# A change to a kernel

A Trainium2 kernel in raw Bass. Each change is traced through the code before it is run; then its result is given, and at the end why.

## The inputs

From the reference program:

~~~python
D_MODEL = 1024
BATCH = 1
SEQ = 512
DEPTH = 2
DEC_BATCH = 8
DEC_SEQ = 16
PAST_LEN = 1024
CHUNK = 64
N_META = 16
Q_BLOCK = 128
EPS = 1e-6
MLA_HEADS = 8
QK_NOPE = 64
QK_ROPE = 32
V_HEAD = 64
Q_LORA = 256
KV_LORA = 128
ROPE_THETA = 10000.0
HG_HEADS = 4
HG_DK = 128
HG_DV = 128
D_FF = 2816
CONV_W = 3
MLA_WIDTH = MLA_HEADS * V_HEAD
HG_KW = HG_HEADS * HG_DK
HG_WIDTH = HG_HEADS * HG_DV
MIX_WIDTH = MLA_WIDTH + HG_WIDTH
IN_WIDTH = Q_LORA + KV_LORA + QK_ROPE + 2 * HG_KW + 2 * HG_WIDTH
kernel_name = 'hymba_mla_hgrn2_convglu_stream_step'
_drawn_inputs = setup_inputs
def setup_inputs(seed: int = 0) -> dict:
    key = jax.random.key(seed)
    ks = jax.random.split(key, 26)
    f32 = jnp.float32
    def nrm(k, shape, scale=1.0):
        return jax.random.normal(k, shape, f32) * scale
    def gain(k, shape):
        return 1.0 + 0.05 * jax.random.normal(k, shape, f32)
    return {
        'x_prompt': nrm(ks[0], (BATCH, SEQ, D_MODEL)),
        'x_sample': nrm(ks[1], (DEC_BATCH, DEC_SEQ, D_MODEL)),
        'cache_kv_latent': nrm(ks[2], (DEPTH, DEC_BATCH, PAST_LEN, KV_LORA)),
        'cache_k_rope': nrm(ks[3], (DEPTH, DEC_BATCH, PAST_LEN, QK_ROPE)),
        'state_hgrn': nrm(ks[4], (DEPTH, DEC_BATCH, HG_HEADS, HG_DK, HG_DV), 0.5),
        'state_ffn_conv': nrm(ks[5], (DEPTH, DEC_BATCH, CONV_W - 1, D_FF)),
        'meta_tokens': nrm(ks[6], (N_META, D_MODEL)),
        'w_in': nrm(ks[7], (DEPTH, D_MODEL, IN_WIDTH), D_MODEL ** -0.5),
        'norm_mix_pre': gain(ks[8], (DEPTH, D_MODEL)),
        'norm_mix_post': gain(ks[9], (DEPTH, D_MODEL)),
        'q_norm': gain(ks[10], (DEPTH, Q_LORA)),
        'kv_norm': gain(ks[11], (DEPTH, KV_LORA)),
        'w_uq': nrm(ks[12], (DEPTH, Q_LORA, MLA_HEADS * (QK_NOPE + QK_ROPE)), Q_LORA ** -0.5),
        'w_uk': nrm(ks[13], (DEPTH, KV_LORA, MLA_HEADS, QK_NOPE), KV_LORA ** -0.5),
        'w_uv': nrm(ks[14], (DEPTH, KV_LORA, MLA_HEADS, V_HEAD), KV_LORA ** -0.5),
        'hg_lower_bounds': 1.0 + 0.1 * jax.random.normal(ks[15], (DEPTH, HG_KW), f32),
        'hg_out_norm': gain(ks[16], (DEPTH, HG_DV)),
        'w_out': nrm(ks[17], (DEPTH, MIX_WIDTH, D_MODEL), MIX_WIDTH ** -0.5),
        'norm_ffn_pre': gain(ks[18], (DEPTH, D_MODEL)),
        'norm_ffn_post': gain(ks[19], (DEPTH, D_MODEL)),
        'w_ffn_up': nrm(ks[20], (DEPTH, D_MODEL, 2 * D_FF), D_MODEL ** -0.5),
        'ffn_conv_w': nrm(ks[21], (DEPTH, CONV_W, D_FF), CONV_W ** -0.5),
        'ffn_conv_b': nrm(ks[22], (DEPTH, D_FF), 0.01),
        'w_ffn_down': nrm(ks[23], (DEPTH, D_FF, D_MODEL), D_FF ** -0.5),
        'final_norm': gain(ks[24], (D_MODEL,)),
    }
def setup_inputs(seed=0):
    import zlib
    import numpy as np
    out = dict(_drawn_inputs(seed))
    spreads = {}
    factors = {'q_norm': 4.356, 'ffn_conv_b': 6.862}
    for name, (base, spread) in spreads.items():
        noise = np.random.default_rng([zlib.crc32(name.encode()), seed]).standard_normal(out[name].shape)
        drawn = base * np.exp(spread * noise) if base else spread * noise
        out[name] = __import__('jax').numpy.asarray(drawn.astype(out[name].dtype))
    for name, factor in factors.items():
        out[name] = (out[name] * factor).astype(out[name].dtype)
    return out
~~~

## The kernel

This version passes the check below. Parts that the changes do not touch are left out, as marked.

~~~python
from contextlib import ExitStack
import numpy as np
import concourse.bass as bass
from concourse import mybir
F32 = mybir.dt.float32
F32R = mybir.dt.float32r
U8 = mybir.dt.uint8
BF16 = mybir.dt.bfloat16
ALU = mybir.AluOpType
ACT = mybir.ActivationFunctionType
AX_X = mybir.AxisListType.X
P = 128
# ... lines 13 to 19 left out
PT = META + SEQ
T = PT + SAMP
HALF = T // 2
PAST = 1024
PC = PAST // P
CH = 64
HM, NOPE, ROPE, VH = 8, 64, 32, 64
QL, KL = 256, 128
HG = 4
FF = 2816
KF = FF // P
FH = KF // 2
EPS = 1e-6
SCALE = float(NOPE + ROPE) ** -0.5
BIG = float(2.0 ** 100)
EXT = PT + 2 + DB * (DT + 2)
LEVELS = [64, 32, 16, 8, 4, 2, 1, 0]
MASK_AT = [0, 64, 128, 192, 520, 848, 1176, 1504, 1648]
W_PIECE = 1024
W_HALF = W_PIECE // 2
N_IN, N_UQ, N_OUT = 20, 2, KD
P_UQ = N_IN
P_OUT = P_UQ + N_UQ
P_UP = P_OUT + N_OUT
S_UP = [P_UP, P_UP + 2 * FH + FH]
# ... lines 45 to 51 stand in the diff
KH = KD // 2
PRODUCTS = 7
B11, B21, T2, T3, T1, T4, B22 = range(PRODUCTS)
LATE = {B11: 1, B21: 0, T2: 1, T3: 0, T1: 0, T4: 1, B22: 0}
PAIRS = (B11, T2, T4)
def group_of(c):
    return next(q for q, (c0, c1) in enumerate(GROUPS) if c0 <= c < c1)
U_PROD, U_PASS, P_CHUNK, P_PASS = {}, {}, {}, {}
_u = _p = P_UP + 2 * NPL
for _q, (_c0, _c1) in enumerate(GROUPS):
    for _c in range(max(_c0, NPL), _c1):
        U_PROD[_c], P_CHUNK[_c] = _u, _p
        _u, _p = _u + PRODUCTS, _p + 2
    U_PASS[_q], P_PASS[_q] = _u, _p
    _u, _p = _u + _c1 - _c0, _p + _c1 - _c0
UNITS_L, PIECES = _u, _p
T_HG = 0
T_LAT = T_HG + 4 * HG
T_UQ = T_LAT + 4
Q_NOPE = {2: (0, 1), 3: (2, 3), 6: (6, 7), 7: (4, 5)}
T_UK = T_UQ + HM
T_OUT = T_UK + HM // 2
T_UP = T_OUT + KD
TILES = T_UP + 2 * NPL
C_MIXPRE, C_MIXPOST, C_FFNPRE, C_FFNPOST = 0, 8, 16, 24
C_QN, C_KVN, C_HGN, C_LB0, C_LB1, C_FIN, C_CB, C_CW = 32, 34, 35, 36, 40, 44, 52, 74
NCOL = C_CW + 3 * KF
def build(nc, a):
    ctx = ExitStack()
    sems = {}
    def sb(stack, name, shape, dt=F32):
        return stack.enter_context(nc.sbuf_tensor(name, shape, dt))
    with ctx:
        def S(name):
            if name not in sems:
# ... lines 87 to 92 left out
        wraw = sb(ctx, "wraw", [P, RAW, W_PIECE])
# ... lines 94 to 182 left out
        gh = sb(ff, "gh", [P, G4, T], F32R)
        gl = sb(ff, "gl", [P, G4, T], F32R)
        cout = sb(ff, "cout", [P, KF, 2 + DB * 2])
        wff = sb(ff, "wff", [P, 2, W_PIECE])
        t23 = sb(ff, "t23", [P, 3, W_HALF])
        t2, t3 = t23[:, 0:2, :], t23[:, 2, :]
        tk = ExitStack()
        Sh = sb(tk, "Sh", [P, 3, KH, HALF], F32R)
        sw = ExitStack()
        Sf = sb(sw, "Sf", [P, 3, KH, HALF])
        sw.close()
        Sl = sb(tk, "Sl", [P, 3, KH, HALF], F32R)
        tk.close()
        ex = ExitStack()
        whi_x = sb(ex, "whi_x", [P, W_PIECE], F32R)
        wlo_x = sb(ex, "wlo_x", [P, W_PIECE], F32R)
        ex.close()
        ff.close()
        def chunk_no(l, c):
            return l * NS + c - NPL
        def unit_of(j, i):
            return j // NS * UNITS_L + U_PROD[j % NS + NPL] + i
        def product_of(u):
            return next(((c, u - u0) for c, u0 in U_PROD.items() if u0 <= u < u0 + PRODUCTS), None)
        def piece_of(u):
# ... lines 208 to 216 stand in the diff
                    return U_PROD[c] + (T4, B22)[p - p0]
            return next((U_PASS[q] + p - p0 for q, p0 in P_PASS.items() if p0 <= p < p0 + GROUPS[q][1] - GROUPS[q][0]), p)
        def parts_of(p):
            for c, p0 in P_CHUNK.items():
                if p0 <= p < p0 + 2:
                    return [(S_UP[c // FH] + 2 * (c % FH) + p - p0, 0, W_PIECE, 0)]
            for q, p0 in P_PASS.items():
                c0, c1 = GROUPS[q]
                if p0 <= p < p0 + c1 - c0:
                    parts, at = [], 0
                    for f in range(8 * (p - p0), 8 * (p - p0) + 8):
                        n, c = f // (c1 - c0), c0 + f % (c1 - c0)
                        b = FH * n + c % FH
                        s, x = S_DOWN[c // FH] + b // 8, P * (b % 8)
                        if parts and parts[-1][0] == s and parts[-1][2] == x:
                            parts[-1] = (s, parts[-1][1], x + P, parts[-1][3])
                        else:
                            parts.append((s, x, x + P, at))
                        at += P
                    return parts
            return [(stored(p), 0, W_PIECE, 0)]
        def stored(p):
            return p + 4 if p < T_LAT else p - T_LAT if p < N_IN else p
        loaded, earlier = {}, {}
        _count, _holds = [0] * 4, [None] * 4
        for _g in range(DEPTH * PIECES):
            _s = raw_slot(_g % PIECES)
# ... lines 244 to 249 left out
        for _g in range(DEPTH * UNITS_L):
            if _g % UNITS_L == UNITS_L - 1:
                ring[_g], users[_g] = None, [_g - UNITS_L + 1 + U_PROD[KF - 1] + T1]
                continue
            _w = 1 if product_of(_g % UNITS_L) else 2
# ... lines 255 to 261 left out
        def unit_in(w, x, g):
# ... lines 263 to 265 left out
            return w[:, ring[g] // 2, c:c + (W_HALF if product_of(g % UNITS_L) else W_PIECE)]
# ... lines 267 to 270 left out
        def pair_of(g):
            k = product_of(g % UNITS_L)
            return k is not None and k[1] in PAIRS and ring[g + 1] == ring[g] + 1 and \
                any(g % UNITS_L in v and g % UNITS_L + 1 in v for v in split_after.values())
# ... lines 275 to 277 left out
        def raw_pair(g):
            c, i = product_of(g % UNITS_L)
            j = chunk_no(g // UNITS_L, c)
            if i == B11:
                return raw_of(P_CHUNK[c]).rearrange("p (a c) -> p a c", a=2)
            if i == T2:
                return t23[:, 0:3:2, :] if j % 2 == 0 else t23[:, 1:3, :]
            return (wraw if raw_slot(P_CHUNK[c]) < 2 else wff)[:, :, W_HALF:W_PIECE]
        def raw_unit(g):
            u = g % UNITS_L
# ... lines 288 to 290 left out
            j = chunk_no(g // UNITS_L, c)
            a, v = raw_of(P_CHUNK[c]), raw_of(P_CHUNK[c] + 1)
            return {B11: a[:, 0:W_HALF], B21: a[:, W_HALF:W_PIECE], T2: t2[:, j % 2, :], T3: t3[:, :],
                    T1: v[:, 0:W_HALF], T4: a[:, W_HALF:W_PIECE], B22: v[:, W_HALF:W_PIECE]}[i]
        def raw_ready(g):
            l, u = divmod(g, UNITS_L)
# ... lines 297 to 299 left out
            if i in (B11, B21):
                return loaded[l * PIECES + P_CHUNK[c]]
            if i == B22:
                return loaded[l * PIECES + P_CHUNK[c] + 1]
            return summed(l, c, i)
        def summed(l, c, i):
            return {T1: "T1", T2: "T2", T3: "T3", T4: "T4"}[i], 16 * (chunk_no(l, c) + 1)
        def act_took(l, c, i):
            return l * (KD + 3 * NS) + KD + 3 * (c - NPL) + i + 1
        def down_copied(l, n):
            return l * (KD + 3 * NS) + n + 1
        def dve_took(l, c):
            return l * (NS + (NQ - 2) * KD + 3) + c - NPL + 1 + (group_of(c) - 1) * KD
        def pb(name):
            return ctx.enter_context(nc.psum_tensor(name, [P, 1024], F32))
        G = [pb("G0"), pb("G1")]
# ... lines 316 to 346 left out
        LV = len(LEVELS)
# ... lines 348 to 362 left out
        def down_added(l, q, n):
            return l * (NS + (NQ - 2) * KD + 3) + GROUPS[q][1] - NPL + (q - 1) * KD + n + 1
        def s_split(l, i):
            return S_DVE * l + (13, 14, 19, 21)[i]
        S_DVE, S_ACT = 21, KH + 5
        def s4_part(x):
            return (gh_f, gl_f)[x][:, G4 - 1, :].rearrange("p (k n) -> p k n", k=2)
        YH = KD - 3
        AH = 3 + YH
        def y2(l, n, x):
            return (2 * l + x) * YH + n - 2
        def half_bank(n, x):
            return (G[0], WB, G[1], G[0] if x else WA, WB if x else G[0])[n - 3]
        def product_no(l, c, i):
            return chunk_no(l, c) * PRODUCTS + i + 1
        def unit_end(g):
            l, u = divmod(g, UNITS_L)
            if product_of(u):
                return "product", product_no(l, *product_of(u))
            for q, u0 in U_PASS.items():
                n = GROUPS[q][1] - GROUPS[q][0]
                if u0 <= u < u0 + n:
                    return "down", down_no(l, q, (8 * (u - u0) + 7) // n)
            t = u if u < P_UQ else T_UQ + 4 * (u - P_UQ) + 3 if u < P_OUT else T_OUT + u - P_OUT if u < P_UP else \
                T_UP + u - P_UP
# ... lines 388 to 394 stand in the diff
            _i = max(_i, _w)
            split_after.setdefault(_i, []).append(_u)
        UNITS = [(h, j) for h in range(HM) for j in range(4)]
        NU = len(UNITS)
        def Pp(h, j):
            n, flat = unit_keys(j), tmp[:, :, :].rearrange("p a n -> p (a n)")
            if h % 2 == 0:
                return Pp_[:, (0, 144, 416, 816)[j]:(0, 144, 416, 816)[j] + n]
            c = (0, 1024, 144, 1344)[j]
            return (R2, flat, R2, Pp_)[j][:, c:c + n]
        def P_scores(j):
            c, n = (0, 144, 0, 400)[j], unit_keys(j)
            return (G[0] if j < 2 else WA)[:, c:c + n]
        def Pt_of(c):
            return Pp_[:, 1872:2064] if c == 3 else Pt[:, (0, 512, 960)[c]:(512, 960, 1280)[c]]
        def unit_keys(j):
            return META + P * (j + 1)
        def sub_halves(t, m):
            v = t[:, 0:T] if m <= 8 else t[:, META:PT]
            v = v.rearrange("p (b m) -> p b m", m=2 * m)
            nb = v.shape[1]
            return v[:, :, 0:m], v[:, :, m:2 * m], v[:, :, m - 1:m].broadcast_to([P, nb, m])
        def keys_used(m):
            return P - m if m > 8 else P
        def span(t, m):
# ... lines 420 to 428 left out
        def xh_slot(i, k):
            return (sq[:, k % 2, :], wff[:, k % 2, 0:T])[i == 2 * DEPTH and k % 4 >= 2]
# ... lines 431 to 439 left out
        def cols_of(x):
            return slice(HALF * x, HALF * x + HALF)
        def bank(ps, x):
            return ps[:, 512 * x:512 * x + HALF]
        block = ctx.enter_context(nc.Block())
        @block.sync
        def _(sp):
            def x_in(x, k):
                sp.dma_start(X[:, k, cols_of(x)], a["xT"][k, :, cols_of(x)]).then_inc(S(x_in_at(x, k)[0]), 16)
# ... lines 449 to 461 left out
            def sum_parts(l, c):
                j, b22 = chunk_no(l, c), a["wstream"][l, S_UP[c // FH] + 2 * (c % FH) + 1][:, W_HALF:W_PIECE]
# ... lines 464 to 469 left out
            for g in range(DEPTH * PIECES):
# ... lines 471 to 473 left out
                    for b in range(2, DB):
                        if b + 1 < DB:
                            latents(l, b + 1)
                        if b == 2:
                            sp.wait_ge(S("oa"), HM * (l + 1))
                        else:
                            sp.wait_ge(S("s_oa"), l * DB + b - 2)
                        sp.dma_start(ctok(b), a["ctok"][l, b]).then_inc(ctok_in(l, b)[0], 16)
                l = g // PIECES
                if g % PIECES == P_OUT + 2:
                    sp.wait_ge(S("sst_out0"), 32 * (l + 1))
                    sp.dma_start(wB, a["wB"][l]).then_inc(S("wB_in"), 16)
                    sp.wait_ge(S("roped"), 2 * l + 1)
                    turned_rows(0)
                    sp.dma_start(Y[96:100, 0:4, :], a["qrows"][:, 0:4, :]).then_inc(S("rows_first"), 16)
                if g % PIECES == P_OUT + 3:
                    sp.wait_ge(S("dec"), HG * (l + 1))
                    sp.wait_ge(S("kpe"), l + 1)
                    key_rows(0, 2, "rows_first")
                    sp.wait_ge(S("o"), HG * (l + 1))
                    key_rows(2, HM, "rows_rest")
                    sp.dma_start(Y[96:100, 4:8, :], a["qrows"][:, 4:8, :]).then_inc(S("rows_rest"), 16)
                    sp.wait_ge(S("roped"), 2 * l + 2)
                    turned_rows(1)
# ... lines 498 to 504 stand in the diff
                for s, lo, hi, at in parts_of(p):
                    sp.dma_start(raw_of(p)[:, at:at + hi - lo], a["wstream"][l, s][:, lo:hi]).then_inc(S(loaded[g][0]), 16)
                for c, p0 in P_CHUNK.items():
                    if p == p0 + 1:
                        sum_parts(l, c)
                if g % PIECES == 6:
                    for i in range(4):
                        sp.dma_start(cos4[32 * i:32 * i + 32, :], a["rope"][64:96, :]).then_inc(S("cos_in"), 16)
                        sp.dma_start(sin4[32 * i:32 * i + 32, :], a["rope"][96:P, :]).then_inc(S("sin_in"), 16)
                if g == 0:
                    x_in(0, 1)
                if g == 1:
                    sp.dma_start(ones[:, :], a["ones"]).then_inc(S("ones"), 16)
                    for k in (3, 5, 7):
                        x_in(0, k)
                if g == 2:
                    for k in (1, 3, 5, 7):
                        x_in(1, k)
                    for t_, name in ((ident, "ident"), (mask_f, "masks"), (reset_f, "reset"), (ind_f, "ind")):
                        sp.dma_start(t_[:, :] if len(t_.shape) == 2 else t_[:, :, :], a[name]).then_inc(S("const"), 16)
            def y_out(x, k):
                sp.wait_ge(S("y_out" if x else "y_scaled"), k + 1)
                sp.dma_start(a["o_y"][k, :, cols_of(x)], Y[:, k, cols_of(x)]).then_inc(S("out"), 16)
            for k in range(3):
# ... lines 529 to 534 left out
        def _(pool):
# ... lines 536 to 570 left out
            def sum_t1(l, c):
                v = raw_of(P_CHUNK[c] + 1)
                name, n = loaded[l * PIECES + P_CHUNK[c] + 1]
# ... lines 574 to 576 left out
            def sum_t2(l, c):
                j, v = chunk_no(l, c), raw_of(P_CHUNK[c] + 1)
# ... lines 579 to 581 left out
            def sum_t3(l, c):
                j = chunk_no(l, c)
# ... lines 584 to 586 left out
            def sum_t4(l, c):
                j, w = chunk_no(l, c), raw_of(P_CHUNK[c])
                pool.wait_ge(S("w_split"), unit_of(j, B21) + 1)
                sum_wait(l, c, T2)
                if c > NPL:
                    sum_wait(l, c - 1, T4)
                pool.dma_start(w[:, W_HALF:W_PIECE], t2[:, j % 2, :], accum_op=ALU.add).then_inc(S("T4"), 16)
            for l in range(DEPTH):
# ... lines 595 to 612 left out
                sum_t1(l, NPL)
                sum_t3(l, NPL)
                sum_t2(l, NPL)
                for c in range(NPL, KF):
                    within = c + 1 < GROUPS[group_of(c)][1]
# ... lines 618 to 620 left out
                    if c + 1 < KF:
# ... lines 622 to 626 left out
        def _(pe):
# ... lines 628 to 632 left out
            def norm_sum(n, ps):
                sem, c = adder[squares(n + 1) - 1]
                pe.wait_ge(S(sem), c)
                mm(bank(ps, 1), ones[:, :], acc[:, cols_of(1)]).then_inc(S("ssum"), 1)
            def norm_sum_a(done, ps):
                pe.wait_ge(S("acc_a"), done)
                mm(bank(ps, 0), ones[:, :], acc[:, cols_of(0)]).then_inc(S("ssum_a"), 1)
            def square_half(i, x, k):
                pe.wait_ge(S("sqh"), 2 * KD * i + KD * x + k + 1)
                mm(bank(WA, x), ones[:, :], xh_slot(i, k)[:, cols_of(x)], k == 0, k == KD - 1).then_inc(S("sqh_summed"), 1)
# ... lines 643 to 660 left out
            def tile(tt, chunks, rh, rl, ready=None, part=None, after=None):
# ... lines 662 to 664 left out
                for i in range(lo, hi):
# ... lines 666 to 671 left out
                    for x in range(2):
                        o = bank(PS(tt), x)
# ... lines 674 to 681 left out
            def in_tile(l, i, part=None, ready=None, after=None):
                g = l * UNITS_L + i
                tile(l * TILES + i, [(g, k * P, k) for k in range(KD)], Hh, Hl, ready, part, after)
            def half_tile(tt, chunks, rh, rl, x, part, done):
                for i in range(*part):
# ... lines 687 to 689 left out
                    o, last = bank(PS(tt), x), i == len(chunks) - 1
                    mm(o, wl, rh[:, k, cols_of(x)], i == 0, False)
                    mm(o, wh, rh[:, k, cols_of(x)], False, False)
                    m = mm(o, wh, rl[:, k, cols_of(x)], False, last)
# ... lines 694 to 705 left out
            def first_two(tt, g, base, i, halves_free, second_free, third_free, between):
                def third(x, k):
                    if not k and third_free[x] is not None:
                        pe.wait_ge(S(third_free[x][0]), third_free[x][1])
                    half_tile(tt + 2, [(g + 2, c * P, c) for c in range(KD)], Hh, Hl, x, (k, k + 1), "tile" if x else None)
                for x in range(2):
                    if x and second_free is None:
                        tile_free(tt)
                        tile_free(tt + 1)
                    elif x:
                        pe.wait_ge(S(second_free[0]), second_free[1])
                    elif halves_free:
                        pe.wait_ge(S(halves_free[0]), halves_free[1])
                    for k in range(KD):
                        pe.wait_ge(S("hl"), base + KD * x + k + 1)
                        for j in range(2):
                            half_tile(tt + j, [(g + j, c * P, c) for c in range(KD)], Hh, Hl, x, (k, k + 1),
                                      "tile" if x else None)
                        if i == x == k == 0:
                            pe.wait_ge(S("ones"), 16)
                        square_half(i, x, k)
                        between(x, k)
                        if halves_free is None:
                            if x:
                                third(0, k)
                        elif KD // 2 <= KD * x + k < KD // 2 + KD:
                            third(0, KD * x + k - KD // 2)
# ... lines 733 to 739 stand in the diff
                def product(i, to, h, m, start):
                    g = unit_of(j, i)
                    pe.wait_ge(S("w_split"), g + 1)
                    wh, wl = w_hi_of(g), w_lo_of(g)
                    for k in range(KH):
                        ws = slice(k * P, k * P + P)
                        mm(to, wl[:, ws], h[:, k, :], start and k == 0, False)
                        mm(to, wh[:, ws], h[:, k, :], False, False)
                        e = mm(to, wh[:, ws], m[:, k, :], False, k == KH - 1)
                    e.then_inc(S("product"), 1)
                if c - 2 >= max(GROUPS[q][0], NPL):
                    pe.wait_ge(S("gl"), 2 * (l * KF + c - 2) + 1)
                else:
                    n = 5 if s else 6
                    if q == 1:
                        pe.wait_ge(S("act_took"), down_copied(l, n))
                    else:
                        pe.wait_ge(S("dve_took"), down_added(l, q - 1, n))
                product(B11, x_, Hh[:, lo, a_], Hl[:, lo, a_], True)
                product(B21, y_, Hh[:, hi, a_], Hl[:, hi, a_], True)
                if c == NPL:
                    pe.wait_ge(S("s_dve"), s_split(l, 0))
                pe.wait_ge(S("act_took"), act_took(l, c, 0))
                product(T2, x_, Sh[:, 1, :, :], Sl[:, 1, :, :], False)
                if c == NPL:
# ... lines 765 to 768 left out
                if c == NPL:
# ... lines 770 to 774 left out
                if c == NPL:
# ... lines 776 to 778 left out
            def down_pass(l, q):
                c0, c1 = GROUPS[q]
                nk = c1 - c0
                def block(n, i, to, x):
                    f = nk * n + i
                    g = l * UNITS_L + U_PASS[q] + f // 8
                    ws = slice(P * (f % 8), P * (f % 8) + P)
                    pe.wait_ge(S("w_split"), g + 1)
                    if n == 0 and x == 0:
                        pe.wait_ge(S("gl"), 2 * (l * KF + c0 + i) + 2)
                    wh, wl, h, m = w_hi_of(g)[:, ws], w_lo_of(g)[:, ws], gh[:, (c0 + i) % G4, :], gl[:, (c0 + i) % G4, :]
                    mm(to, wl, h[:, cols_of(x)], i == 0, False)
                    mm(to, wh, h[:, cols_of(x)], False, False)
                    return mm(to, wh, m[:, cols_of(x)], False, i == nk - 1)
                def blocks(n, i0, i1):
                    for i in range(i0, i1):
                        for x in range(2):
                            e = block(n, i, bank(down_bank(n), x), x)
# ... lines 797 to 803 left out
                for n in range(3):
# ... lines 805 to 809 left out
                    elif n != 1:
                        pe.wait_ge(S("gl"), 2 * (l * KF + c1 - 2 + n // 2) + 1)
# ... lines 812 to 823 left out
                def half(n, x, i0=0, i1=nk):
                    to = bank(half_bank(n, x), x)
# ... lines 826 to 843 left out
            def level(l, h, lv):
# ... lines 845 to 856 left out
                bank = 512 * (lv % 2)
# ... lines 858 to 861 left out
                for j in range(4):
                    cs = slice(META + P * j, META + P * j + P)
                    if m == 32:
                        for p0 in (0, 64):
                            c0 = META + P * j + p0
                            e = mm(WA[p0:p0 + m, bank + w * j + p0 // 2:bank + w * j + p0 // 2 + m], zk[:, c0:c0 + m],
# ... lines 868 to 870 left out
                    e = mm(WA[0:nk, bank + w * j:bank + w * j + w], zk[:, cs.start:cs.start + nk], later(cs, w))
                if not m:
                    pe.wait_ge(S("A_taken"), n)
                if m <= 8:
                    c = bank + 256 if m else 0
# ... lines 876 to 1029 left out
            for l in range(DEPTH):
                g0, t0, n0 = l * UNITS_L, l * TILES, l * N_NORM
# ... lines 1032 to 1193 left out
                first_two(t0 + T_UP, g0 + P_UP, l * SPLITS + 2 * KD + 2, 2 * l + 1, ("evac_a", 3 * l + 3), None,
                          ((f"evac{third % 2}", slot_use(third)), None), sum_mix_out)
                pe.wait_ge(S("rstd"), n0 + N_FFNPRE + 1)
                for i in range(3, 2 * NPL):
                    tile(t0 + T_UP + i, [(g0 + P_UP + i, k * P, k) for k in range(KD)], Hh, Hl)
                for q, (c0, c1) in enumerate(GROUPS):
                    for c in range(max(c0, NPL), c1):
# ... lines 1201 to 1208 left out
        def _(act):
            count, last = {}, []
            def did(ins, name, at=None, by=1):
                count[name] = at or count.get(name, 0) + by
                last[:] = [name]
                ins.then_inc(S(name), by)
# ... lines 1215 to 1223 left out
            def x_in(x, ks):
                for k in ks:
                    act.dma_start(X[:, k, cols_of(x)], a["xT"][k, :, cols_of(x)]).then_inc(S(x_in_at(x, k)[0]), 16)
# ... lines 1227 to 1243 left out
            def rstd_half(x, last):
                step(f(R[:, cols_of(x)], bank(WA, x), ACT.Ln, scale=1.0 / D, bias=eps[:, 0:1]))
                did(f(R[:, cols_of(x)], R[:, cols_of(x)], ACT.Exp, scale=-0.5), last)
# ... lines 1247 to 1257 left out
            def square_xh(i, x, k):
                if xh_uses_before(i, x, k) > 0:
                    act.wait_ge(S("sqh_summed"), xh_uses_before(i, x, k))
                did(f(xh_slot(i, k)[:, cols_of(x)], X[:, k, cols_of(x)], ACT.Square), "sqh")
            def high_xh(l, c_w, x, k):
                did(f(Hh[:, k, cols_of(x)], X[:, k, cols_of(x)], ACT.Copy, scale=cols[:, l, c_w + k:c_w + k + 1]), "hh")
# ... lines 1264 to 1271 left out
            def w_high(l, u):
                g = l * UNITS_L + u
                if g >= DEPTH * UNITS_L:
# ... lines 1275 to 1282 left out
            def w_high_two(l, u):
                g = l * UNITS_L + u
# ... lines 1285 to 1289 left out
            def highs(l, u):
                for e in range(split_to[0], u + 1):
                    for v in split_after.get(e, ()):
                        if v == UNITS_L - 1:
                            continue
                        if pair_of(l * UNITS_L + v):
                            w_high_two(l, v)
                        elif not pair_of(l * UNITS_L + v - 1):
                            w_high(l, v)
                split_to[0] = u + 1
            for l in range(DEPTH):
# ... lines 1301 to 1548 left out
                w_high(l, P_UP)
                high(0, 0)
                square(0, 0)
                w_high(l, P_UP + 1)
# ... lines 1553 to 1559 left out
                w_high(l, P_UP + 2)
# ... lines 1561 to 1579 left out
                w_high(l, P_UP + 3)
# ... lines 1581 to 1584 left out
                def conv_first(c):
                    act.wait_ge(S("ax"), l * KF + c + 1)
# ... lines 1587 to 1591 left out
                def silu(c):
                    act.wait_ge(S("conv"), 1 + l * KF + c + 1)
                    k, d = l * KF + c, tmp[:, c % 2, :]
# ... lines 1595 to 1598 left out
                def g_high(c):
                    act.wait_ge(S("gl"), 2 * (l * KF + c) + 1)
                    if c >= G4:
                        act.wait_ge(S("down"), down_no(l, group_of(c - G4), KD - 1))
                    did(f(gh[:, c % G4, :], tmp[:, c % 2, :], ACT.Copy), "gh")
                def s_high(to, src, n, scale=1.0):
                    act.wait_ge(S("s_dve"), S_DVE * l + n)
                    did(f(to, src, ACT.Copy, scale=scale), "s_act")
                w_high(l, P_UP + 4)
                for k in range(KH):
                    did(f(Sf[:, 0, k, :], X[:, k, cols_of(1)], ACT.Copy, scale=cols[:, l, C_FFNPRE + k:C_FFNPRE + k + 1]), "s_act")
                act.wait_ge(S("cst_in"), 16 * (l + 1))
                halo(0)
                conv_first(0)
                halo(1)
                carry(0)
                w_high(l, P_UP + 5)
                silu(0)
                conv_first(1)
                carry(1)
                g_high(0)
                silu(1)
                w_high(l, P_UP + 6)
                g_high(1)
                halo(2)
                conv_first(2)
                carry(2)
                s_high(Sh[:, 1, :, :], Sf[:, 1, :, :], 8, -1.0)
                s_high(Sh[:, 2, :, :], Sf[:, 2, :, :], 4)
# ... lines 1628 to 1634 stand in the diff
                        conv_first(pending)
                        carry(pending)
                    highs(l, u0 - 1)
                    after(B11)
                    act.wait_ge(S("ax"), l * KF + c)
                    did(f(p1, bank(G[s], 0), ACT.Copy), "act_took")
                    if pending is not None:
                        silu(pending)
                    halo(c)
                    highs(l, u0 + B21)
                    after(T2)
                    did(f(u2, bank(G[s], 0), ACT.Copy), "act_took")
                    highs(l, u0 + T2)
                    after(T3)
                    act.wait_ge(S("gl"), 2 * (l * KF + c) - 1)
                    did(f(p7[:, :], bank(WA, s), ACT.Copy), "act_took")
                    if pending is not None:
                        g_high(pending)
                    highs(l, u0 + T1)
                    highs(l, u0 + T4)
                for q, (c0, c1) in enumerate(GROUPS):
                    for c in range(max(c0, NPL), c1):
                        chunk(c, c - 1 if c > max(c0, NPL) else None)
                    last_c, u0, nk = max(c1 - 1, NPL - 1), U_PASS[q], c1 - c0
                    if q:
                        conv_first(last_c)
                        carry(last_c)
                        highs(l, u0 - 1)
                        silu(last_c)
                    else:
                        highs(l, u0 - 1)
                    g_high(last_c)
                    if q == NQ - 1:
                        w_high(l, UNITS_L - 1)
                    for n in range(KD):
# ... lines 1670 to 1672 left out
                        if not q and n == 5:
                            s_high(Sh[:, 0, :, :], Sf[:, 0, :, :], 18)
                            act.wait_ge(S("tile"), t0 + T_UP + 2 * NPL)
                            for x in range(2):
                                s_high(Hh[:, 2 * x:2 * x + 2, cols_of(1)], s4_part(x), 12, -1.0)
                        if q and q < NQ - 1 and nk * (n + 1) % 8 == 0:
                            highs(l, u0 + nk * (n + 1) // 8 - 1)
                        if not q and n >= 5:
                            highs(l, u0 + nk * (n + 1) // 8 - 1)
# ... lines 1682 to 1688 left out
                def scale_y(n, x):
                    did(f(Y[:, n, cols_of(x)], Y[:, n, cols_of(x)], ACT.Copy,
                          scale=cols[:, l, C_FFNPOST + n:C_FFNPOST + n + 1]), "y_b" if x else "act")
                for n in range(3, KD):
# ... lines 1693 to 1698 left out
                    did(f(sq[:, c % 2, cols_of(0)], Y[:, n, cols_of(0)], ACT.Square), "sqa")
                    scale_y(n, 0)
                def ffn_out_b(n):
# ... lines 1702 to 1704 left out
                    did(f(sq[:, c % 2, cols_of(1)], Y[:, n, cols_of(1)], ACT.Square), "sq")
# ... lines 1706 to 1714 left out
                def scale_out(x, k):
                    act.wait_ge(S("s_dve"), S_DVE * DEPTH + KD * x + k + 1)
                    did(f(Y[:, k, cols_of(x)], Y[:, k, cols_of(x)], ACT.Copy, scale=cols[:, 0, C_FIN + k:C_FIN + k + 1]),
# ... lines 1718 to 1791 left out
        def _(dve):
            count, last = {}, []
            def did(ins, name, at=None, by=1):
                count[name] = at or count.get(name, 0) + by
                last[:] = [name]
                ins.then_inc(S(name), by)
# ... lines 1798 to 1805 left out
            tt_, ts, stt, cp = (op(k) for k in (dve.tensor_tensor, dve.tensor_scalar, dve.scalar_tensor_tensor,
# ... lines 1807 to 1830 left out
            def split_cq(l):
                for k in range(2):
                    did(stt(tmp[:, k, :], (hv(HG - 2), hk(HG - 2))[k], col(l, C_QN + k), R2[:, :], ALU.mult, ALU.mult), "hf")
# ... lines 1834 to 1836 left out
            def rest_of_xh(l, base, c_w, x, k):
                dve.wait_ge(S("hh"), base + KD * x + k + 1)
                did(stt(Hl[:, k, cols_of(x)], X[:, k, cols_of(x)], col(l, c_w + k), Hh[:, k, cols_of(x)],
                        ALU.mult, ALU.subtract), "hl")
            def rotate(tt, dst, scale=1.0, slot=0):
                ps = G[tt % 2]
                step(stt(two(tmp[64:96, slot, :]), halves(ps, HALF, 96, P), scale, two(sin4[96:P, :]), ALU.mult, ALU.mult))
                evac(tt, stt(two(dst), halves(ps, HALF, 64, 96), scale, two(cos4[64:96, :]), ALU.mult, ALU.mult))
            def spread(x, n):
                return R[:, cols_of(x)].rearrange("p (a n) -> p a n", a=1).broadcast_to([P, n, HALF])
            def residual(x, k, n=1):
                t_, xs = tmp[:, 0:n, cols_of(x)], X[:, k:k + n, cols_of(x)]
                step(tt_(t_, Y[:, k:k + n, cols_of(x)], spread(x, n), ALU.mult))
                did(tt_(xs, xs, t_, ALU.add), "x", by=n)
            def add_square_a(n, k, done):
                c = squares(n) + k
                dve.wait_ge(S("sqa"), done)
                did(tt_(acc[:, cols_of(0)], acc[:, cols_of(0)], sq[:, c % 2, cols_of(0)], ALU.add), "acc_a")
            def add_square_b(n, k):
                c = squares(n) + k
                dve.wait_ge(S("sq"), c + 1)
                did(tt_(acc[:, cols_of(1)], acc[:, cols_of(1)], sq[:, c % 2, cols_of(1)], ALU.add), "sq_added")
# ... lines 1859 to 1861 left out
            def w_low(l, u):
                g = l * UNITS_L + u
                if g < DEPTH * UNITS_L:
# ... lines 1865 to 1870 left out
            def lows(l, u):
                for e in range(split_to[0], u + 1):
                    for v in split_after.get(e, ()):
                        if v == UNITS_L - 1:
                            continue
                        if pair_of(l * UNITS_L + v):
                            w_low_two(l, v)
                        elif not pair_of(l * UNITS_L + v - 1):
                            w_low(l, v)
                split_to[0] = max(split_to[0], u + 1)
            def w_low_two(l, u):
                g = l * UNITS_L + u
# ... lines 1883 to 1901 left out
            def hg_take(l, h, lv):
                n, m, bank = (l * HG + h) * LV + lv, LEVELS[lv], 512 * (lv % 2)
                dve.wait_ge(S("A"), n + 1)
                mk = masks[:, MASK_AT[lv]:MASK_AT[lv + 1]]
                if m == 32:
                    for p0 in (0, 64):
                        o = Am[p0:p0 + m, 0:512].rearrange("p (j t) -> p j t", j=4)[:, :, p0 + m:p0 + 2 * m]
                        e = cp(o, WA[p0:p0 + m, bank:bank + 256].rearrange("p (j t) -> p j t", j=4)
                               [:, :, p0 // 2:p0 // 2 + m])
                        did(e, "A_taken" if p0 else "dve")
                elif m > 8:
                    nk = keys_used(m)
                    o = Am[0:nk, 0:512].rearrange("p (j b m) -> p j b m", j=4, m=2 * m)[:, :, :, m:2 * m]
                    did(keep(o, mk[0:nk, :].rearrange("p (a b m) -> p a b m", a=1, m=m).broadcast_to([nk, 4, 64 // m, m]),
                             WA[0:nk, bank:bank + 256].rearrange("p (j b m) -> p j b m", j=4, m=m)), "A_taken")
                elif m:
                    w = mk.shape[1]
                    o = Am[:, 0:2 * w].rearrange("p (b m) -> p b m", m=2 * m)[:, :, m:2 * m]
                    did(keep(o, mk.rearrange("p (b m) -> p b m", m=m),
                             WA[:, bank:bank + w].rearrange("p (b m) -> p b m", m=m)), "A_taken")
                else:
                    step(keep(Am[:, 0:512].rearrange("p (j t) -> p j t", j=4),
                              mk[:, 0:P].rearrange("p (a t) -> p a t", a=1).broadcast_to([P, 4, P]),
                              WA[:, bank:bank + 512].rearrange("p (j t) -> p j t", j=4)))
                    did(keep(Am[:, 512:T], mk, WA[:, 0:T - 512]), "A_taken")
            for l in range(DEPTH):
# ... lines 1928 to 1978 left out
                def turn_queries(half):
                    if half:
                        dve.wait_ge(S("roped"), 2 * l + 1)
                    for i, table in ((0, cos4), (1, sin4)):
                        tt = t0 + T_UQ + 4 * half + i
                        dve.wait_ge(S("tile"), tt + 1)
                        evac(tt, stt(two(tmp[:, i, :]), halves(G[tt % 2]), SCALE, two(table[:, :]), ALU.mult, ALU.mult))
# ... lines 1986 to 2024 left out
                for h in range(HG):
# ... lines 2026 to 2073 left out
                    else:
                        take_nope(3)
                        dve.wait_ge(S("rstd"), n0 + N_CKV + 1)
                        did(stt(kvn[:, :], kvn[:, :], col(l, C_KVN), R2[:, :], ALU.mult, ALU.mult), "kvn")
# ... lines 2078 to 2084 left out
                    for j in range(4):
                        dve.wait_ge(S("state"), 5 * n + j + 1)
                        e_ = META + P * (j + 1) - 1
                        did(stt(st[:, j + 1, :], st[:, j, :], DE[:, 1, e_:e_ + 1], WA[:, P * j:P * j + P], ALU.mult, ALU.add), "state")
# ... lines 2089 to 2096 left out
                    def gated_out(to, src):
                        return stt(ob[:, h, to], src, col(l, C_HGN), gate[:, h % 2, to], ALU.mult, ALU.mult)
# ... lines 2099 to 2219 left out
                w_low(l, P_UP)
                w_low(l, P_UP + 1)
# ... lines 2222 to 2227 left out
                w_low(l, P_UP + 2)
# ... lines 2229 to 2248 left out
                w_low(l, P_UP + 3)
                dve.wait_ge(S("rstd"), n0 + N_FFNPRE + 1)
                step(fill(ax[:, :, 0:2], 0.0))
                def conv_rest(c):
                    dve.wait_ge(S("silu"), 2 * (l * KF + c) + 1)
                    n_ = EXT - 2
                    for i in (1, 2):
                        did(stt(cc[:, 0:n_], ax[:, c % 2, i:i + n_], col(l, C_CW + i * KF + c), cc[:, 0:n_], ALU.mult, ALU.add),
                            "conv" if i == 2 else "dve")
                def plain_a(c):
                    tt = t0 + T_UP + 2 * c
                    s_, ps = ax[:, c % 2, :], PS(tt)
                    sv = samples(s_[:, 2 + PT:EXT], DT + 2)
                    dve.wait_ge(S("tile"), tt + 1)
                    step(tt_(s_[:, 2:2 + HALF], ps[:, 0:HALF], R[:, 0:HALF], ALU.mult))
                    step(tt_(s_[:, 2 + HALF:2 + PT], ps[:, 512:512 + PT - HALF], R[:, HALF:PT], ALU.mult))
                    evac(tt, tt_(sv[:, :, 2:], samples(ps[:, 512 + PT - HALF:512 + HALF]), samples(R[:, PT:T]), ALU.mult))
                    did(mark(), "ax")
                def plain_v(c):
                    tt = t0 + T_UP + 2 * c + 1
                    d = two(tmp[:, c % 2, :])
                    dve.wait_ge(S("silu"), 2 * (l * KF + c) + 2)
                    dve.wait_ge(S("tile"), tt + 1)
                    evac(tt, tt_(d, halves(PS(tt)), d, ALU.mult))
                    did(mark(), "gl")
                def g_low(c):
                    dve.wait_ge(S("gh"), l * KF + c + 1)
                    did(tt_(gl[:, c % G4, :], tmp[:, c % 2, :], gh[:, c % G4, :], ALU.subtract), "gl")
                def times_v(c):
                    d = tmp[:, c % 2, :]
                    dve.wait_ge(S("silu"), 2 * (l * KF + c) + 2)
# ... lines 2280 to 2286 stand in the diff
                    if scale == 1.0:
                        did(tt_(to, src, hi_, ALU.subtract), "s_dve")
                    else:
                        did(stt(to, src, scale, hi_, ALU.mult, ALU.subtract), "s_dve")
                def s_sum(to, k, x, minus, plus=False):
                    did(stt(to, X[:, k, cols_of(x)], col(l, C_FFNPRE + k), minus, ALU.mult, ALU.add if plus else ALU.subtract),
                        "s_dve")
                plain_a(0)
                plain_a(1)
                w_low(l, P_UP + 4)
                conv_rest(0)
                dve.wait_ge(S("s_act"), S_ACT * l + KH)
                for k in range(KH):
                    s_sum(Sf[:, 2, k, :], k, 0, Sf[:, 0, k, :])
                plain_v(0)
                w_low(l, P_UP + 5)
                conv_rest(1)
                g_low(0)
                for k in range(KH):
                    s_sum(Sf[:, 1, k, :], KH + k, 1, Sf[:, 2, k, :], True)
                plain_v(1)
                plain_a(2)
                w_low(l, P_UP + 6)
                conv_rest(2)
                g_low(1)
                plain_v(2)
                w_low(l, P_UP + 7)
                for k in range(KH):
                    s_sum(s4_part(k // 2)[:, k % 2, :], KH + k, 0, Sf[:, 1, k, :])
# ... lines 2316 to 2322 stand in the diff
                    lows(l, u0 - 2)
                    if pending is not None:
                        conv_rest(pending)
                    after(B21)
                    dve.wait_ge(S("act_took"), act_took(l, c, 0))
                    step(tt_(s_[:, 2:2 + HALF], bank(G[s], 1), p1, ALU.add))
                    step(tt_(s_[:, 2:2 + HALF], s_[:, 2:2 + HALF], R[:, cols_of(0)], ALU.mult))
                    if pending is not None:
                        times_v(pending)
                    lows(l, u0 + T2)
                    if pending is not None:
                        g_low(pending)
                    after(T1)
                    dve.wait_ge(S("act_took"), act_took(l, c, 2))
                    did(tt_(p7[:, :], p7[:, :], bank(G[s], 0), ALU.add), "dve_took")
                    lows(l, u0 + T1)
                    after(T4)
                    step(tt_(u2, u2, bank(WA, s), ALU.add))
                    sv = samples(s_[:, 2 + PT:EXT], DT + 2)
                    step(tt_(s_[:, 2 + HALF:2 + PT], u2[:, 0:PT - HALF], R[:, HALF:PT], ALU.mult))
                    did(tt_(sv[:, :, 2:], samples(u2[:, PT - HALF:HALF]), samples(R[:, PT:T]), ALU.mult), "ax")
                for q, (c0, c1) in enumerate(GROUPS):
                    for c in range(max(c0, NPL), c1):
                        chunk(c, c - 1 if c > max(c0, NPL) else None)
                    last_c, u0, nk = max(c1 - 1, NPL - 1), U_PASS[q], c1 - c0
                    lows(l, u0 - 2)
                    if q:
                        conv_rest(last_c)
                        lows(l, u0 - 1)
                        times_v(last_c)
                    else:
                        g_low(last_c)
                        lows(l, u0 - 1)
# ... lines 2356 to 2358 left out
                        for x in range(2):
                            s_low(3 + x, Hl[:, 2 * x:2 * x + 2, cols_of(1)], s4_part(x),
                                  Hh[:, 2 * x:2 * x + 2, cols_of(1)], -1.0)
# ... lines 2362 to 2365 left out
                    if q == NQ - 1:
                        w_low(l, UNITS_L - 1)
                    for n in range(KD if q < NQ - 1 else 3):
# ... lines 2369 to 2378 left out
                        if q < NQ - 1 and nk * (n + 1) % 8 == 0:
                            lows(l, u0 + nk * (n + 1) // 8 - 1)
                split_to[0] = 0
                w_low(l + 1, 0)
                for n in range(3, KD):
                    dve.wait_ge(S("half_a"), AH * l + n + 1)
                    did(tt_(Y[:, n, cols_of(0)], Y[:, n, cols_of(0)], bank(half_bank(n, 0), 0), ALU.add), "y2")
# ... lines 2386 to 2388 left out
                def ffn_out_b(n):
                    dve.wait_ge(S("down"), down_no(l, NQ - 1, n))
                    did(tt_(Y[:, n, cols_of(1)], Y[:, n, cols_of(1)], bank(half_bank(n, 1), 1), ALU.add), "y2")
# ... lines 2392 to 2457 left out
            def out_a(k):
                dve.wait_ge(S("rstd_end"), 1)
                did(tt_(Y[:, k:k + 2, cols_of(0)], X[:, k:k + 2, cols_of(0)], spread(0, 2), ALU.mult), "s_dve", by=2)
# ... lines 2461 to 2469 left out
            for k in range(KD):
                did(stt(Y[:, k, cols_of(1)], X[:, k, cols_of(1)], col(0, C_FIN + k), R[:, cols_of(1)],
                        ALU.mult, ALU.mult), "y_out")
def layouts(x):
# ... lines 2474 to 2493 left out
    for l in range(DEPTH):
        up = x["w_ffn_up"][l]
        av = np.stack([up[:, :FF].reshape(D, KF, P), up[:, FF:].reshape(D, KF, P)], 2).reshape(D, 2 * FF)
# ... lines 2497 to 2512 left out
    ins["cst"] = x["state_ffn_conv"].transpose(0, 3, 1, 2).reshape(DEPTH, KF, P, DB * 2).transpose(0, 2, 1, 3)\
        .reshape(DEPTH, P, KF * DB * 2)
    def col(v):
        return v.reshape(v.shape[0], -1, P)
    both = lambda v: np.stack([v, v])
    pack = np.concatenate([
# ... lines 2519 to 2521 left out
        both(x["final_norm"].reshape(KD, P)), col(x["ffn_conv_b"]), x["ffn_conv_w"].reshape(DEPTH, CONV * KF, P)], 1)
# ... lines 2523 to 2546 left out
OUTS = {
    "o_y": (KD, P, T), "o_kv": (DEPTH, P, T), "o_kpe": (DEPTH, ROPE, T), "o_pst": (DEPTH, HG, P, P),
    "o_sst": (DEPTH, HG, P, DB * P), "o_conv": (DEPTH, P, KF, 2 + DB * 2),
# ... lines 2550 to 2572 left out
~~~

## The check

Each version is built for the chip and then run in the instruction-level simulator with its race detector on. The run must end, and the outputs must be finite and agree with the reference within bounds. A version can fail by a data race, a semaphore race, a deadlock, NaN or inf, wrong values, a read of memory that it has not written, or a refusal by the build. The simulator fills memory that was never written with NaN and refuses most reads of bytes that still belong to an earlier tile.

## Change 1, to the kernel above

~~~diff
--- before.py
+++ after.py
@@ -45,7 +45,7 @@
 S_DOWN = [s + 2 * FH for s in S_UP]
 RAW, SPL = 2, 3
 NPL = 3
-GROUPS = [(0, 2), (2, 6), (6, 10), (10, 14), (14, 18), (18, KF)]
+GROUPS = [(0, 3), (3, 7), (7, 11), (11, 15), (15, 19), (19, KF)]
 NQ = len(GROUPS)
 NS = KF - NPL
 G4 = 4
@@ -208,9 +208,10 @@
             q = next((q for q, u0 in U_PASS.items() if u0 <= u < u0 + GROUPS[q][1] - GROUPS[q][0]), None)
             return u if q is None else P_PASS[q] + u - U_PASS[q]
         def raw_slot(p):
-            return p % 2 if p < P_UP + 2 * NPL else p % 4
+            return p % 2 if p < P_UP + 2 * NPL else (p - P_UP - 2 * NPL) % 4 if p < P_CHUNK[NPL] else (p - P_CHUNK[NPL]) % 4
         def raw_of(p):
-            return wraw[:, p % 2, :] if raw_slot(p) < 2 else wff[:, p % 2, :]
+            s = raw_slot(p)
+            return wraw[:, s, :] if s < 2 else wff[:, s - 2, :]
         def last_unit(p):
             for c, p0 in P_CHUNK.items():
                 if p0 <= p < p0 + 2:
@@ -388,7 +389,7 @@
             return "tile", l * TILES + t + 1
         split_after = {}
         _i = P_UP + 2 * NPL - 1
-        for _u in range(U_PROD[NPL], UNITS_L):
+        for _u in range(P_UP + 2 * NPL + 2, UNITS_L):
             _w, _k = max(users[UNITS_L + _u]) - UNITS_L, product_of(_u)
             if _k and product_of(_w):
                 _w += LATE[_k[1]]
@@ -498,7 +499,7 @@
                 p = g % PIECES
                 if earlier[g] is not None:
                     sp.wait_ge(S("w_split"), earlier[g] // PIECES * UNITS_L + last_unit(earlier[g] % PIECES) + 1)
-                if p == P_CHUNK[NPL]:
+                if p == P_UP + 2 * NPL + 2:
                     sp.wait_ge(S("oas_taken"), l + 1)
                     sp.wait_ge(S("ob_split"), HG * (l + 1))
                     sp.wait_ge(S("out"), 32 * (l + 1))
@@ -733,7 +734,7 @@
                 for k in range(KD):
                     third(1, k)
             def chunk(l, c):
-                j, s, q = chunk_no(l, c), c % 2, group_of(c)
+                j, s, q = chunk_no(l, c), (c + 1) % 2, group_of(c)
                 x_, y_, z_ = bank(G[s], 0), bank(G[s], 1), bank(WA, s)
                 lo, hi = slice(0, KH), slice(KH, KD)
                 a_, b_ = cols_of(0), cols_of(1)
@@ -1628,7 +1629,7 @@
                 silu(2)
                 w_high(l, P_UP + 7)
                 def chunk(c, pending):
-                    u0, s = U_PROD[c], c % 2
+                    u0, s = U_PROD[c], (c + 1) % 2
                     def after(i):
                         act.wait_ge(S("product"), product_no(l, c, i))
                     if pending is not None:
@@ -2280,7 +2281,7 @@
                     if group_of(c) == NQ - 1:
                         step(tt_(d, d, R[:, :], ALU.mult))
                     dve.wait_ge(S("product"), product_no(l, c, B22))
-                    did(stt(d[:, cols_of(0)], bank(G[c % 2], 0), -1.0, d[:, cols_of(0)], ALU.mult, ALU.mult), "dve")
+                    did(stt(d[:, cols_of(0)], bank(G[(c + 1) % 2], 0), -1.0, d[:, cols_of(0)], ALU.mult, ALU.mult), "dve")
                     did(stt(d[:, cols_of(1)], p7[:, :], -1.0, d[:, cols_of(1)], ALU.mult, ALU.mult), "gl")
                 def s_low(i, to, src, hi_, scale=1.0):
                     dve.wait_ge(S("s_act"), S_ACT * l + KH + i + 1)
@@ -2316,7 +2317,7 @@
                 s_low(0, Sl[:, 1, :, :], Sf[:, 1, :, :], Sh[:, 1, :, :], -1.0)
                 s_low(1, Sl[:, 2, :, :], Sf[:, 2, :, :], Sh[:, 2, :, :])
                 def chunk(c, pending):
-                    u0, s = U_PROD[c], c % 2
+                    u0, s = U_PROD[c], (c + 1) % 2
                     s_ = ax[:, c % 2, :]
                     def after(i):
                         dve.wait_ge(S("product"), product_no(l, c, i))
~~~

### Trace

1. Hunks in order.
 - `GROUPS` moves every boundary up by one; the last group is `(19, 22)` with 3 chunks, and group 0 has 3.
 - `raw_slot`/`raw_of` change the raw weight slots in `wraw`/`wff`.
 - `split_after` starts at unit `P_UP + 2 * NPL + 2`.
 - SP's gate before the first `wff` write moves to `p == P_UP + 2 * NPL + 2`.
 - In PE `chunk`, ACT `chunk`, DVE `times_v` and DVE `chunk`, the PSUM choice `c % 2` becomes `(c + 1) % 2`, for `G[s]` and `bank(WA, s)`.

2. Tables. KF=22, P_UP=30, so pass 0 starts at unit 36, piece 36. New: `U_PASS[0]`=36, `P_PASS[0]`=36; `U_PROD[3]`=39, `P_CHUNK[3]`=39. Group 1 has 28 product units, pass at unit 67, piece 47. Later groups start at units 71, 103, 135, 167 and pieces 51, 63, 75, 87. The last group: chunks at units 167, 174, 181, pass at 188 to 190; pieces 87, 89, 91, pass 93 to 95. UNITS_L=191 and PIECES=96, the same totals as before.

3. Raw slots. Pieces 36, 37, 38 take 0, 1, 2. Pieces 39, 40 take 0, 1; 41, 42 take 2, 3; pass 1 at 47 to 50 takes 0 to 3; piece 51 is 0 again. The last pass takes 2, 3, 0. Every chunk starts at slot 0 or 2, so `raw_pair`, which picks `wraw` or `wff` whole for T4/B22, sees both halves in one tensor. `raw_of` indexes `wff[:, s - 2, :]`, in range. This closes.

4. Does the gate still precede the first `wff` write? Piece 38 is the first with slot 2, and the gate is at p = 30+6+2 = 38. `sum_parts`, which fills the sum buffers, runs at p=40, later on the same queue. Closed.

5. Does `parts_of` cope with nk=3? Piece 36 takes f=0..7, n=f//3, c=f%3, b=11n+c, giving blocks 0,1,2,11,12,13,22,23. The merge needs the same s and adjoining x, so each run is one DMA. Pass 5 gives b = 11n + 8..10, within 88 blocks of `S_DOWN[1]`. In range.

6. Unit splits around pass 0. ACT and DVE split 36 and 37 as `P_UP + 6` and `P_UP + 7`. Unit 38 now belongs to `split_after`. The ring code is partly left out; a full unit naturally follows unit 35's slot, giving event 35, and both `highs(l, u0 - 1)` and `lows(l, u0 - 1)` reach event 35 before the n loop. At n=5 ACT calls `highs(l, 37)`, at n=7 `highs(l, 38)`; DVE calls `lows(l, 38)` at n=7. Unit 37 ends at down n = 15//3 = 5 and unit 38 at 23//3 = 7, each reached without help from the products. No cycle is visible in the printed lines.

7. `gh`/`gl` slots. `g_high(c)` for c=4 waits for group 0's pass, c=7 for group 1's. Group 1 uses slots 3,0,1,2; the last uses 3,0,1. Four slots suffice. Slot 3 also holds `s4_part`, read at n=5 of pass 0; chunk 3's `g_high` waits `gl` from `times_v(3)`, which comes later on DVE than those reads. Closed.

8. PSUM parity at the start of a group. PE uses `n = 5 if s else 6`: a chunk with s=0 needs down n=6 taken out of `G[0]`, one with s=1 needs n=5 out of `G[1]`. Chunk 3 has s=0 and waits 6; chunk 4 has s=1 and waits 5. Chunks 7, 11, 15, 19 also start with s=0. Consistent with all engines, since the parity was changed in all four places.

9. PSUM parity at the end of a group. The down pass waits `elif n != 1: pe.wait_ge(S("gl"), 2 * (l * KF + c1 - 2 + n // 2) + 1)`. For n=0 this awaits `times_v(c1-2)`, for n=2 `times_v(c1-1)`, and n=1 needs none. With old even c1, chunk c1-2 had s=0 and c1-1 had s=1, so n=0 goes to `G[0]` and n=2 to `G[1]`, with n=1 in `WB`. `down_bank` itself is left out. The `n = 5 if s else 6` line agrees with a cycle of three, and `half_bank` gives `G[0], WB, G[1]` for n=3, 4, 5.
 - Group 1 (3,7): chunk 5 s=0, chunk 6 s=1. Right.
 - Groups 2 to 4: 9, 13, 17 have s=0; 10, 14, 18 have s=1. Right.
 - Group 5 (19,22): chunk 19 s=0, chunk 20 s=1, chunk 21 s=(22)%2=0. The order is reversed.

10. Follow group 5, layer 0. PE finishes chunk 21; its B22 result lies in `bank(G[0], 0)`. DVE must read it in `times_v(21)`: `stt(d[:, cols_of(0)], bank(G[(c + 1) % 2], 0), ...)`, after `product >= product_no(l, 21, B22)`. PE goes on to n=0 with a wait for gl >= 2*20+1 = 41. That is `times_v(20)`, issued by DVE inside `chunk(21)` before `after(T1)`, so it is met already and says nothing of chunk 21's read.

11. Does another wait cover it? `block(0, 0, ...)` waits `w_split >= 189` and gl >= 2*19+2 = 40. Unit 188's ring slot can only have been held by units up to 187, so its split falls in `lows(l, u0 - 1)` or earlier, and DVE runs that before `times_v(last_c)`. The gl wait in `block` that would cover chunk 21, 2*21+2 = 44, comes only at i=2. Blocks i=0 and i=1 are already written, the first with the start flag, to both halves of `G[0]`. Nothing orders PE's write with DVE's read. The Trainium skill's PSUM page says TensorE and VectorE on the same bank and quadrant must be ordered by a semaphore, or they collide. The branch above the `elif` is left out; a special case there for the last group is not shown, and the diff touches nothing in `down_pass`.

12. Remaining places. The odd 21-unit product run now stands before the last pass; its realignment lies in hidden ring code, which already met an odd run in old group 1. Piece 95 in slot 0 follows piece 91, and next-layer piece 0 waits for unit 190's split, issued before `w_low(l + 1, 0)`. No deadlock shows.

13. Weighing: the parity repair fits groups 1 to 4 but not the 3-chunk last group, where down n=0 can overwrite `G[0]` before `times_v(21)` has read it. The forecast is a data race in PSUM, met first in layer 0's last pass; wrong values would be only its consequence. The doubt left is the unseen `down_bank` and branch.

Verdict before the run: it fails with a data race (chance of passing: 9 in 100).

### Result

The version failed with a data race.

~~~text
PsumBankConflict: PSUM bank conflict (core 0): DVE READ(G0) and the earlier PE WRITE(G0) both use PSUM bank 0, partitions 0-31, and nothing orders them: the earlier instruction is PE instruction #5078 and engine DVE is only synchronized with PE instructions through #5069.
Prior Instruction I-7997 :  PE Matmult out=[dt.float32@G0_set:[[1024, 128], [1, 328]]] in=[dt.float32r@gl_set:[[2624, 128], [1, 328]], dt.float32r@whi_set+2176:[[3072, 128], [1, 128]]] start_tensor_calc=False stop_tensor_calc=False tile_size=(128, 128) tile_position=(0, 0) 
Current Instruction I-22608 : DVE TensorScalarPtr wait:S[dve]>=299 out=[dt.float32@tmp_set+656:[[1312, 128], [1, 328]]] in=[dt.float32@G0_set:[[1024, 128], [1, 328]], -1, dt.float32@tmp_set+656:[[1312, 128], [1, 328]]] op0=AluOpType.mult reverse0=False op1=AluOpType.mult reverse1=False apply_transpose=False is_tensor_scalar_addr=False is_scalar_tensor_tensor=True is_tensor_tensor_scan=False negate_second_output=False  update:S[dve]++1
~~~

## Trying a fix

Steps 9 to 11 found this fault. The DVE read of `G0` at `tmp_set+656` is `times_v(21)`; PE #5078, reading `gl_set` slot 0, is chunk 20's block at n=0. DVE knows PE only through #5069. The wait must cover the read of the last chunk held in the bank being overwritten.

~~~diff
--- before.py
+++ after.py
@@ -810,5 +810,5 @@
                         pe.wait_ge(S(f"evac{(l * TILES + T_UP + 2) % 2}"), slot_use(l * TILES + T_UP + 2))
                     elif n != 1:
-                        pe.wait_ge(S("gl"), 2 * (l * KF + c1 - 2 + n // 2) + 1)
+                        pe.wait_ge(S("gl"), 2 * (l * KF + c1 - 2 + (c1 - 1 + n // 2) % 2) + 1)
                     elif q == 1:
                         pe.wait_ge(S("act_took"), down_copied(l, KD - 1))
~~~

For c1 = 22 the wait at n=0 becomes gl >= 43 in layer 0, reached only by `times_v(21)`; n=2 then needs 41. For c1 = 7, 11, 15 and 19 nothing changes. `times_v(21)` needs finished products and splits, not this down pass, so a deadlock is unlikely. The risks are the left-out branch above the `elif` and a second fault in the shortened last pass or in layer 1's ring. They weigh moderately. Chance of passing: 80 in 100.

The patched version passed the check.

The run confirms that the `elif` line is reached in the last pass and that the new wait neither deadlocks nor uncovers another fault; the patched version was not run on a chip. The patch cures the fault with the order that `G[0]` needs. It gives up the overlap of blocks i=0 and i=1 at n=0 with `times_v(21)`. The change is kept whole, and no other printed place needs mending.

## Why change 1 failed

The rule that decides the case: before the pass overwrites a bank, a wait must cover the read of the last chunk whose result lies in that bank. It may name that chunk or one whose read comes later on the same engine. The passing kernel at the start used `c % 2` with every `c1` even, so chunk `c1 - 2` was always the one in `G[0]`.

The rule comes from the message and the Trainium skill's PSUM page. A chip could be harmed too: that page has colliding reads return wrong data, and the code also lets the result be overwritten.

The trace in hindsight. The forecast was right. Steps 9 to 11 decided it: the reversed order in group (19, 22), the gl wait of 41 that covers the reads up to chunk 20 and not that of chunk 21, and 44 coming only at i=2.

The first result settles the doubt over the n=0 bank in `down_bank`: the message shows PE writing `G0` in block i=1 of the pass. The pass of the patched version, which alters only the line under the `elif`, shows that the left-out branch does not take this case away.

Steps 6 and 12 rested partly on left-out ring lines ("naturally follows unit 35's slot"), and steps 8 and 9 on the left-out `down_bank`. The patched version leaves the slots, the gate and the parity as the failing version has them, so its pass supports steps 3 to 8. No second fault showed.

To carry over. When group boundaries move in a kernel that picks PSUM banks by index parity, check for every group, the shorter last one included, that the following pass's wait covers the last read of the bank that the pass overwrites.
